# A change to a kernel

A Trainium2 kernel in raw Bass. Each change is traced through the code before it is run; then its result is given, and at the end why.

## The inputs

From the reference program:

~~~python
D_MODEL = 1024
BATCH = 1
SEQ = 512
DEPTH = 2
DEC_BATCH = 8
DEC_SEQ = 4
PAST_LEN = 256
PAGE_SIZE = 128
N_A = DEPTH // 2
N_B = DEPTH - N_A
RWKV_HEAD_DIM = 64
RWKV_HEADS = D_MODEL // RWKV_HEAD_DIM
DECAY_LORA = 64
AAA_LORA = 64
MV_LORA = 32
GATE_LORA = 160
NSA_HEADS = 16
NSA_KV_HEADS = 4
NSA_HEAD_DIM = D_MODEL // NSA_HEADS
NSA_GROUP = NSA_HEADS // NSA_KV_HEADS
CMP_STRIDE = 16
CMP_LEN = 32
CMP_R = CMP_LEN // CMP_STRIDE
CMP_HIDDEN = 256
SEL_BLOCK = 64
SEL_TOP = 16
WINDOW = 512
Q_BLOCK = 64
N_GROUPS = 4
GROUP_EXPERTS = 4
N_EXPERTS = N_GROUPS * GROUP_EXPERTS
EXPERT_TOP = 2
EXPERT_FF = 512
NORM_EPS = 1e-6
LNX_EPS = 64e-5
NEG = -1e30
kernel_name = 'yoco_rwkv7_nsa_hmoe_step'
~~~

## The kernel

This version passes the check below. Parts that the changes do not touch are left out, as marked.

~~~python
import concourse.bass as bass
from concourse import mybir
from contextlib import ExitStack
F32 = mybir.dt.float32
I32 = mybir.dt.int32
ALU = mybir.AluOpType
ACT = mybir.ActivationFunctionType
AX = mybir.AxisListType
D = 1024
KT = D // 128
SEQ = 512
DB, DS = 8, 4
NS = DB * DS
T = SEQ + NS
# ... lines 15 to 17 left out
CH = 64
NCH = SEQ // CH
NQ = NCH // 2
G, HD, NH, HG = 4, 64, 16, 4
# ... lines 22 to 31 left out
def allocate(nc, ctx, io):
    B = Bufs()
    def sb(stack, name, shape, dt=F32):
        return stack.enter_context(nc.sbuf_tensor(name, shape, dt))
    B.ident = sb(ctx, "ident", [128, 128])
    B.ones = sb(ctx, "ones", [128, 128])
    B.upper = sb(ctx, "upper", [128, 128])
    B.zeros = sb(ctx, "zeros", [128, 256])
    B.idx = sb(ctx, "idx", [128, 16])
    B.pairs = [sb(ctx, f"pairs{l}", [128, 1], I32) for l in range(2)]
    B.eps_rms = sb(ctx, "eps_rms", [128, 1])
    B.eps_lnx = sb(ctx, "eps_lnx", [128, 1])
    B.xT = sb(ctx, "xT", [128, KT, T])
    B.fT = sb(ctx, "fT", [128, KT, T])
    B.vT = sb(ctx, "vT", [128, 5, 128])
    B.modT = sb(ctx, "modT", [128, 112, NC])
    B.coef = sb(ctx, "coef", [128, KT, NC])
    B.rstd = sb(ctx, "rstd", [128, T])
    B.tmp_s = sb(ctx, "tmp_s", [128, 2, NS])
    rw = ExitStack()
    B.blk_ones = sb(rw, "blk_ones", [128, 128])
    B.up2 = sb(rw, "up2", [128, 2, CH])
    B.low = sb(rw, "low", [128, CH])
    B.up16 = sb(rw, "up16", [128, CH])
    B.low16 = sb(rw, "low16", [128, CH])
    B.offu = {m: sb(rw, f"offu{m}", [128, CH]) for m in (16, 32)}
    B.id64 = sb(rw, "id64", [128, CH])
    B.s_up2 = sb(rw, "s_up2", [128, 2, NS])
    B.row_sel = sb(rw, "row_sel", [128, DB])
    B.row_v = sb(rw, "row_v", [128, 1])
    B.half_cols = sb(rw, "half_cols", [128, 4, KT])
    B.seg_start = sb(rw, "seg_start", [128, T])
    B.head_in = sb(rw, "head_in", [128, PAIRS, 16])
    B.mixed = sb(rw, "mixed", [128, D])
    B.mixed2 = sb(rw, "mixed2", [128, T])
    B.head_out, B.g2b = B.mixed[0:16].rearrange("k (p m) -> k p m", p=PAIRS), B.mixed[32:64]
    B.kinv, B.hg2 = B.mixed2[0:16], B.mixed2[32:64]
    B.fac = sb(rw, "fac", [128, PAIRS, NCH])
    B.facs = sb(rw, "facs", [128, PAIRS, DB])
    B.rkv = [sb(rw, f"rkv{i}", [128, KT, T]) for i in range(3)]
    B.hwa = sb(rw, "hwa", [128, T])
    B.hw, B.ha = B.hwa[0:64], B.hwa[64:128]
    B.hg = sb(rw, "hg", [128, T])
    B.wa2 = sb(rw, "wa2", [128, D])
    B.w2, B.a2 = B.wa2[0:64], B.wa2[64:128]
    B.g2 = sb(rw, "g2", [128, D])
    st = ExitStack()
    B.xt = sb(st, "xt", [128, 5, D])
    B.vs = sb(st, "vs", [128, 5, 128])
    B.low128 = sb(st, "low128", [128, 128])
    B.up128 = sb(st, "up128", [128, 2, 128])
    B.bm = {m: sb(st, f"bm{m}", [128, 128]) for m in (4, 16, 32)}
    B.cact = sb(st, "cact", [128, NC, KT])
    B.adaw = [sb(st, f"adaw{i}", [128, KT, 512]) for i in range(3)]
    B.adas = [sb(st, f"adas{i}", [NC, 512]) for i in range(2)]
    st.close()
    st = ExitStack()
    B.xx = sb(st, "xx", [128, KT, T])
    B.xm = [sb(st, f"xm{i}", [128, KT, T]) for i in range(2)]
    B.wp = [sb(st, f"wp{i}", [128, KT, 128]) for i in range(WP)]
    B.w1 = sb(st, "w1", [128, KT, 64])
    B.a1 = sb(st, "a1", [128, KT, 64])
    B.g1 = sb(st, "g1", [128, KT, 160])
    B.lasth = sb(st, "lasth", [128, NC, KT])
    B.lasto = sb(st, "lasto", [NC * KT, 128])
    st.close()
    st = ExitStack()
    B.p = {n: B.fT[:, i] for i, n in enumerate(("sg", "cum", "ta", "km", "kk", "e1", "e2", "en"))}
    B.AR = [sb(st, f"AR{i}", [128, 2, T]) for i in range(2)]
    B.BK = sb(st, "BK", [128, 2, T])
    B.tokV = [sb(st, f"tokV{i}", [128, NQ, 128]) for i in range(2)]
    B.tokk = [sb(st, f"tokk{i}", [128, NQ, 128]) for i in range(2)]
    B.tokb = [sb(st, f"tokb{i}", [128, NQ, 128]) for i in range(2)]
    B.AV = [sb(st, f"AV{i}", [128, NQ, 2, 2, HD]) for i in range(2)]
    B.U = sb(st, "U", [128, 2, NQ, CH])
# ... lines 107 to 112 stand in the diff
    B.Ak = sb(st, "Ak", [128, 2, NQ, CH])
    B.Rk = [sb(st, f"Rk{i}", [128, 2, NQ, CH]) for i in range(2)]
    B.WU = sb(st, "WU", [128, NQ, 2, 2, HD])
    B.At = sb(st, "At", [128, 2, NQ, HD])
    B.DB = sb(st, "DB", [128, 2, NQ, HD])
    B.RP = sb(st, "RP", [128, 2, NQ, CH])
    B.Y0 = sb(st, "Y0", [128, NQ, 2, HD])
    B.STh = sb(st, "STh", [128, NCH + 1, HD])
    B.yt = [sb(st, f"yt{i}", [128, 9, HD]) for i in range(2)]
    B.STs = [sb(st, f"STs{i}", [128, DB, HD]) for i in range(2)]
    B.stio = sb(st, "stio", [128, DB * 128])
    B.stin = B.stio[64:128].rearrange("i (b h j) -> i b h j", b=DB, h=2)
    B.stouts = B.stio[0:64].rearrange("i (b m) -> i b m", b=DB)
    B.stoutp = sb(st, "stoutp", [HD, 128])
    B.GT = sb(st, "GT", [128, 2, 64])
    B.XAR = sb(st, "XAR", [128, 2, 64])
    B.BKs = sb(st, "BKs", [128, HD])
    B.UV = sb(st, "UV", [128, HD])
    B.UVm = B.WU[:, 0:2].rearrange("p q h k j -> p (q h k) j")
    B.ysm = [sb(st, f"ysm{i}", [128, HD]) for i in range(2)]
    B.nmean = sb(st, "nmean", [128, 9])
    B.ssq = sb(st, "ssq", [128, 9])
    B.rstdy = sb(st, "rstdy", [128, 9])
    st.close()
# ... lines 137 to 139 left out
    B.ps = ctx.enter_context(nc.psum_tensor("bank", [128, 8, 512], F32))
    B.bank = [B.ps[:, i, :] for i in range(8)]
# ... lines 142 to 146 left out
    B.sem = sem
# ... lines 148 to 155 left out
def mod(B, layer, which):
    at = layer * 48 + which * KT
    return B.modT[:, at:at + KT, :]
def program(nc, io, out):
    ctx = ExitStack()
    with ctx:
        B = allocate(nc, ctx, io)
        S = B.sem
        block = ctx.enter_context(nc.Block())
        ident, bank = B.ident, B.bank
        @block.gpsimd
        def _(pool):
# ... lines 168 to 194 left out
            for h in range(2):
                keep(B.head_in[hs(h)], [[-2, PAIRS], [1, 16]], -h, 0, ALU.not_equal, 1.0)
# ... lines 197 to 199 left out
            link(pool.memset(B.seg_start[:, 0:SEQ:CH], 0.0))
# ... lines 201 to 361 left out
        def _(act):
            act.wait_ge(S("in_ev"), 1)
            act.activation(B.cact[:].rearrange("p n k -> p (n k)"), B.vT[:, 0, 0:72], ACT.Silu).then_inc(S("cact_ready"), 1)
            for j in range(28):
# ... lines 366 to 368 left out
                act.activation(B.adas[j % 2][:], bank[j % 2][0:NC, :], ACT.Copy).then_inc(S("ada_rows"), 1)
            act_norm(act, B, 0)
            act_scale(act, B, 0, mod(B, 0, 0))
            for n in range(56):
# ... lines 373 to 376 left out
                if n < 48:
                    s, m = n // 16, n % 16 // 2
                    ins = act.activation(B.rkv[s][:, m, half(h)], bank[rkv_bank(n)][:, 0:HALF], ACT.Copy)
                else:
                    dst, fn = [(B.hw, ACT.Tanh), (B.ha, ACT.Copy), (B.hg[:], ACT.Sigmoid), (B.hg2, ACT.Sigmoid)][(n - 48) // 2]
# ... lines 382 to 393 left out
        def _(dve):
            for g in range(11):
# ... lines 396 to 400 left out
                elif g == 1:
                    ins = dve.tensor_copy(B.vT[:, 4, 0:112], bank[1][:, 0:112])
                elif g < 10:
# ... lines 404 to 410 left out
            for h in range(2):
                r, c = at(h), at(h)
                dve.tensor_copy(B.up2[r], B.up128[r, :, c])
                dve.tensor_copy(B.low[r], B.low128[r, c])
                dve.tensor_copy(B.id64[r], ident[r, c])
# ... lines 416 to 419 left out
            for Q in range(4):
                r = slice(32 * Q, 32 * Q + 32)
                dve.tensor_tensor(B.s_up2[r], B.up128[r, :, r], B.bm[4][r, r].unsqueeze(1).to_broadcast([32, 2, 32]), ALU.mult)
# ... lines 423 to 430 left out
            for j in range(28):
                dve.wait_ge(S("ada_tr"), j + 1)
                bias = B.vT[:, 4, 4 * j:4 * j + 4].unsqueeze(2).to_broadcast([128, 4, NC])
# ... lines 434 to 442 left out
            hs = h[:, :, SEQ:T].rearrange("p k (b s) -> p k b s", s=DS)
            xs = B.xx[:, :, SEQ:T].rearrange("p k (b s) -> p k b s", s=DS)
            dve.tensor_tensor(xs[:, :, :, 1:DS], hs[:, :, :, 0:DS - 1], hs[:, :, :, 1:DS], ALU.subtract)
            dve.tensor_tensor(xs[:, :, :, 0], B.vT[:, 1, 0:64].rearrange("p (b k) -> p k b", k=KT), hs[:, :, :, 0], ALU.subtract)
            dve.tensor_copy(B.lasth[:, 0, :], h[:, :, SEQ - 1])
            dve.tensor_copy(B.lasth[:, 1:NC, :].rearrange("p n k -> p k n"), hs[:, :, :, DS - 1]).then_inc(S("lasth_ready"), 1)
# ... lines 449 to 467 left out
    S = B.sem
# ... lines 469 to 476 left out
    S = B.sem
# ... lines 478 to 483 left out
    S = B.sem
# ... lines 485 to 489 left out
def dve_norm(dve, B, n, i, gain, shift, scale):
    S = B.sem
    g = vec(B, gain)
    if scale is not None:
        dve.scalar_tensor_tensor(out=B.coef[:], in0=scale, scalar=1.0, in1=g.unsqueeze(2).to_broadcast([128, KT, NC]),
                                 op0=ALU.add, op1=ALU.mult)
    if n is not None:
# ... lines 497 to 499 left out
    if scale is None:
# ... lines 501 to 508 left out
    dve.tensor_tensor(fs, fs, B.coef[:, :, 1:NC].unsqueeze(3).to_broadcast([128, KT, DB, DS]), ALU.mult)
    dve.drain()
    dve.tensor_tensor(fs, fs, shift[:, :, 1:NC].unsqueeze(3).to_broadcast([128, KT, DB, DS]), ALU.add)
# ... lines 512 to 515 left out
UNITS4 = [(q, h, r) for q in range(NQ) for h in range(2) for r in range(2)]
TILES4 = [(h, r) for h in range(2) for r in range(2)]
def hs(h):
    return slice(h * HD, (h + 1) * HD)
def at(i, w=HD):
    return slice(i * w, (i + 1) * w)
def chunk(q, r):
    return slice((2 * q + r) * CH, (2 * q + r + 1) * CH)
# ... lines 524 to 554 left out
def dve_rwkv(dve, B):
    S = B.sem
# ... lines 557 to 561 left out
    for Q in (1, 3):
        r = slice(32 * Q, 32 * Q + 32)
        dve.tensor_copy(B.GT[r, :, 32:64], B.ident[r, r].unsqueeze(1).to_broadcast([32, 2, 32]))
# ... lines 565 to 582 left out
def pe_first(pe, B, a, c, d, s):
    S, bank, ident = B.sem, B.bank, B.ident
# ... lines 585 to 610 left out
    if prep and s == 4:
        pe.wait_ge(S("tok_ev"), 2 * a + 1)
        pe.wait_ge(S("prep_dve"), 6 * a + 6)
        for i in range(2):
            for q in range(NQ):
                mm = pe.transpose(bank[5 + i][:, at(q, 128)], B.BK[:, i, at(q, 128)], ident[:])
        mm.then_inc(S("tok_mm"), 1)
    if prep and s == 5:
        pe.wait_ge(S("gram_ev"), 3 * a + 1)
        for q, h, r in UNITS4:
            mm = pe.matmul(bank[5 + h][hs(r), at(q, 128)], B.BK[hs(h), 0, chunk(q, r)], B.AR[a % 2][hs(h), :, chunk(q, r)], start=True, stop=True)
            if q == NQ - 1:
                mm.then_inc(S("gram_mm"), 1)
    if prep and s == 6:
        pe.wait_ge(S("tail_act"), 2 * d + 2) if d >= 0 else pe.wait_ge(S("gram_ev"), 3 * a + 2)
        for q, h, r in UNITS4:
            mm = pe.matmul(bank[5 + h][hs(r), at(q)], B.AR[a % 2][hs(h), 0, chunk(q, r)], B.BK[hs(h), 1, chunk(q, r)], start=True, stop=True)
# ... lines 628 to 636 left out
def pe_second(pe, B, a, b, c, d, s):
    S, bank, ident = B.sem, B.bank, B.ident
# ... lines 639 to 645 left out
    if prep and s == 3:
        pe.wait_ge(S("prep_dve"), 6 * a + 4)
        pe.wait_ge(S("prep_dve"), 6 * a + 5)
        for i, src in enumerate([B.rkv[2][:, a], B.AR[a % 2][:, 0]]):
            for q in range(NQ):
                mm = pe.transpose(bank[5 + i][:, at(q, 128)], src[:, at(q, 128)], ident[:])
        mm.then_inc(S("tok_mm"), 1)
    if prep and s == 4:
        pe.wait_ge(S("tok_ev"), 2 * a + 2)
        for q, h, r in UNITS4:
            mm = pe.matmul(bank[5 + h][hs(r), at(q, 128)], B.BK[hs(h), 1, chunk(q, r)], B.AR[a % 2][hs(h), :, chunk(q, r)], start=True, stop=True)
            if q == NQ - 1:
                mm.then_inc(S("gram_mm"), 1)
    if 0 <= d < PAIRS and s == 5:
# ... lines 660 to 662 left out
            pe.wait_ge(S("st_out_s_ev"), min(b, PAIRS))
            pe.wait_ge(S("st_out_p_ev"), min(c, PAIRS))
        pe.wait_ge(S("tail_dve"), 2 * d + 2)
        for q in range(NQ):
            mm = pe.transpose(bank[5][:, at(q, 128)], B.yt[d % 2][:, 2 * q:2 * q + 2, :].rearrange("p h i -> p (h i)"), ident[:])
        mm.then_inc(S("tail_mm"), 1)
        for h in range(2):
            pe.matmul(bank[6][hs(h), 0:NS], B.yt[d % 2][hs(h), 8, :], ident[hs(h), 64 * h:64 * h + NS], start=True, stop=True).then_inc(S("tail_mm"), 1)
    if prep and s == 6:
        pe.wait_ge(S("gram_ev"), 3 * a + 3)
        pe.wait_ge(S("state_loaded"), 32 * (a + 1))
        for i in range(DB):
            mm = pe.transpose(bank[5][:, at(i)], B.stin[:, i].rearrange("i h j -> i (h j)"), ident[64:128, 64:128])
        mm.then_inc(S("st_in_mm"), 1)
    if s == 7:
        if 0 <= d < PAIRS:
            pe.wait_ge(S("pair_done"), d + 1)
        elif prep:
            pe.wait_ge(S("st_in"), a + 1)
        if 0 <= c < PAIRS:
            pe.wait_ge(S("chunk_ev"), 7 * (c + 1))
            pe.transpose(bank[5][0:HD, 0:128], B.STh[:, NCH], ident[:]).then_inc(S("st_out_p_mm"), 1)
        if 0 <= b < PAIRS:
            pe.wait_ge(S("samp_ev"), 8 * (b + 1))
            for i in range(DB):
# ... lines 688 to 694 stand in the diff
        pe.wait_ge(S("tok_ev"), 2 * (b + 1))
        if b >= 1:
            pe.wait_ge(S("inv_dve"), 7 * b)
    else:
        if s in (1, 2, 3):
            pe.wait_ge(S("inv_act"), 5 * b + s)
        if s in (5, 7):
# ... lines 702 to 748 stand in the diff
    if s == 0:
        pe.wait_ge(S("inv_dve"), 7 * (c + 1))
        pe.wait_ge(S("inv_act"), 5 * c + 1)
        if c >= 1:
            pe.wait_ge(S("post_dve"), 3 * c)
        for q, h, r in UNITS4:
            n = 2 * q + h
            mm = pe.matmul(bank[3 + n // 4][hs(r), at(n % 4, 128)], B.Tt[x][hs(r), h, q], B.AV[x][hs(r), q, h].rearrange("s k j -> s (k j)"),
                           start=True, stop=True)
            if n == 7:
                mm.then_inc(S("post_mm"), 1)
    if s == 1:
        pe.wait_ge(S("post_act"), 2 * c + 1)
        for q in range(NQ):
            for h, r in TILES4:
                pe.matmul(bank[3 + r][hs(h), at(q)], B.WU[hs(r), q, h, 0], B.tokb[x][hs(r), q, hs(h)], start=True, stop=True)
            for h, r in TILES4:
                pe.matmul(bank[3 + r][hs(h), at(NQ + q)], B.tokk[x][hs(r), q, hs(h)], B.tokV[x][hs(r), q, hs(h)], start=True, stop=False)
            for h, r in TILES4:
                mm = pe.matmul(bank[3 + r][hs(h), at(NQ + q)], B.tokb[x][hs(r), q, hs(h)], B.WU[hs(r), q, h, 1], start=False, stop=True)
                if q == NQ - 1:
                    mm.then_inc(S("post_mm"), 1)
    if s == 2:
        pe.wait_ge(S("post_dve"), 3 * c + 1)
        for q, h, r in UNITS4:
            mm = pe.matmul(bank[3 + r][hs(h), at(q)], B.WU[hs(r), q, h, 0], B.Rb[x][hs(r), h, q], start=True, stop=True)
            if q == NQ - 1:
                mm.then_inc(S("post_mm"), 1)
    if s == 3:
        pe.wait_ge(S("post_dve"), 3 * c + 2)
        pe_chunk(pe, B, c, 1)
        for q, h, r in UNITS4:
            o, p = bank[4][hs(r), at(2 * q + h)], hs(r)
            pe.matmul(o, B.Rk[x][p, h, q], B.tokV[x][p, q, hs(h)], start=True, stop=False)
# ... lines 783 to 787 left out
    if s == 7:
        pe.wait_ge(S("chunk_ev"), 7 * (c + 1))
        pe.wait_ge(S("post_act"), 2 * c + 2)
        for q, h, r in UNITS4:
            mm = pe.matmul(bank[3 + h][hs(r), at(q)], B.RP[hs(h), r, q], B.STh[hs(h), 2 * q + r], start=True, stop=True)
            if q == NQ - 1:
                mm.then_inc(S("post_mm"), 1)
def pe_chunk(pe, B, c, k):
    S = B.sem
    if k >= 2:
        pe.wait_ge(S("chunk_ev"), 7 * c + k - 1)
    for h in range(2):
        pe.matmul(B.bank[3][hs(h), 0:HD], B.At[hs(h), k % 2, k // 2], B.STh[hs(h), k], start=True, stop=True).then_inc(S("chunk_mm"), 1)
def dve_chunk(dve, B, c, k):
    S = B.sem
# ... lines 803 to 806 left out
def act_post(act, B, c, s):
    S = B.sem
    if s == 0:
        act.wait_ge(S("post_mm"), 16 * c + 2)
        act.activation(B.WU[:].rearrange("p q h k j -> p (q h k j)"), B.ps[:, 3:5, :].rearrange("p b n -> p (b n)"), ACT.Copy).then_inc(S("post_act"), 1)
    if s == 3:
        act.wait_ge(S("post_mm"), 16 * c + 12)
        act.activation(B.Y0[:].rearrange("p q h i -> p (q h i)"), B.bank[4], ACT.Copy).then_inc(S("post_act"), 1)
def dve_post(dve, B, c, s):
    S = B.sem
    x = c % 2
    pair = lambda lo: B.ps[:, 3:5, lo:lo + 256].rearrange("p r (q t) -> p r q t", q=NQ)
    if s == 1:
        dve.wait_ge(S("post_mm"), 16 * c + 6)
        dve.tensor_tensor(B.At[:].rearrange("p r q j -> p (r q) j"), B.ps[:, 3:5, 0:256].rearrange("p r (q j) -> p r q j", q=NQ),
                          B.id64[:].unsqueeze(1).to_broadcast([128, 8, HD]), ALU.add)
        fac = B.fac[:, c].rearrange("p (q r) -> p r q", r=2).unsqueeze(3).to_broadcast([128, 2, NQ, HD])
# ... lines 824 to 836 left out
def act_prep(act, B, a, s):
    S, P = B.sem, B.p
    both = lambda t: t.rearrange("p (h t) -> p h t", h=2)
    col = lambda i: B.half_cols[:, i, a:a + 1]
    if s == 0:
        act.wait_ge(S("prep_mm"), 4 * a + 1)
        act.activation(both(P["sg"]), B.ps[:, 5:7, 0:HALF], ACT.Tanh, bias=col(0), scale=0.5).then_inc(S("prep_act"), 1)
# ... lines 844 to 847 left out
        act.activation(both(P["ta"]), B.ps[:, 5:7, 0:HALF], ACT.Tanh, bias=col(1), scale=0.5).then_inc(S("prep_act"), 1)
        act.drain()
        act.activation(P["km"], P["ta"], ACT.Identity, bias=col(3), scale=col(2)).then_inc(S("prep_act"), 1)
    if s == 1:
# ... lines 852 to 855 left out
        act.activation(B.fac[:, a], P["cum"][:, CH - 1:SEQ:CH], ACT.Exp, scale=-LOG_RATE)
        act.activation(B.facs[:, a], P["cum"][:, SEQ + DS - 1:T:DS], ACT.Exp, scale=-LOG_RATE).then_inc(S("prep_act"), 1)
    if s == 3:
        act.wait_ge(S("tok_mm"), 2 * a + 1)
        act.activation(B.tokV[a % 2][:].rearrange("p q m -> p (q m)"), B.bank[5], ACT.Copy)
        act.activation(B.AV[a % 2][:, :, :, 0, :], B.bank[6].rearrange("p (q h j) -> p q h j", q=NQ, h=2), ACT.Copy).then_inc(S("tok_ev"), 1)
    if s == 4:
        act.wait_ge(S("tok_mm"), 2 * a + 2)
        act.activation(B.tokk[a % 2][:].rearrange("p q m -> p (q m)"), B.bank[5], ACT.Copy)
        act.activation(B.tokb[a % 2][:].rearrange("p q m -> p (q m)"), B.bank[6], ACT.Copy).then_inc(S("tok_ev"), 1)
    if s == 6:
        act.wait_ge(S("st_in_mm"), a + 1)
        act.activation(B.STs[a % 2][:].rearrange("p b i -> p (b i)"), B.bank[5], ACT.Copy).then_inc(S("st_in"), 1)
def dve_prep(dve, B, a, s):
    S, P, ps = B.sem, B.p, B.ps
    r, k, v = (B.rkv[i][:, a, :] for i in range(3))
    AR, BK = B.AR[a % 2], B.BK
    both = lambda t: t.rearrange("p (h t) -> p h t", h=2)
    n8 = lambda t: t[:].rearrange("p h q t -> p (h q) t")
    m8 = lambda m: m.unsqueeze(1).to_broadcast([128, 8, CH])
# ... lines 876 to 882 left out
    if s == 1:
        dve.wait_ge(S("prep_act"), 4 * a + 3)
        dve.tensor_tensor(P["km"], P["km"], k, ALU.mult)
        dve.scalar_tensor_tensor(out=P["ta"], in0=P["ta"], scalar=1.0, in1=P["kk"], op0=ALU.add, op1=ALU.mult)
        if a >= 1:
            dve.wait_ge(S("samp_mm"), 24 * (a - 1) + 12)
        dve.drain()
        dve.scalar_tensor_tensor(out=BK[:, 0, :], in0=r, scalar=vec(B, "r_k")[:, a:a + 1], in1=P["km"], op0=ALU.mult, op1=ALU.mult)\
           .then_inc(S("prep_dve"), 1)
        dve.wait_ge(S("prep_mm"), 4 * a + 3)
        dve.tensor_tensor(both(P["ta"]), ps[:, 5:7, 0:HALF], both(P["ta"]), ALU.mult).then_inc(S("prep_dve"), 1)
    if s == 2:
        dve.wait_ge(S("prep_mm"), 4 * a + 4)
        dve.tensor_tensor(both(k), ps[:, 5:7, 0:HALF], both(v), ALU.mult).then_inc(S("prep_dve"), 1)
        dve.wait_ge(S("prep_act"), 4 * a + 4)
        dve.drain()
        dve.tensor_tensor(AR[:, 0, :], P["kk"], P["e1"], ALU.mult)
        dve.tensor_tensor(AR[:, 1, :], r, P["e2"], ALU.mult).then_inc(S("prep_dve"), 1)
    if s == 3:
        dve.tensor_tensor(BK[:, 0, :], P["km"], P["en"], ALU.mult)
        dve.tensor_tensor(BK[:, 1, :], P["ta"], P["en"], ALU.mult).then_inc(S("prep_dve"), 1)
    if s == 4:
        dve.wait_ge(S("gram_mm"), 12 * a + 4)
        g = ps[:, 5:7, :].rearrange("p h (q k t) -> p h q k t", q=NQ, k=2)
        dve.tensor_tensor(n8(B.U), g[:, :, :, 0], m8(B.up16[:]), ALU.mult)
# ... lines 908 to 913 stand in the diff
        dve.tensor_tensor(n8(B.Rk[a % 2]), g[:, :, :, 1], m8(B.up2[:, 1]), ALU.mult).then_inc(S("gram_ev"), 1)
    if s == 6:
        dve.wait_ge(S("gram_mm"), 12 * a + 12)
        g = ps[:, 5:7, 0:256].rearrange("p h (q t) -> p h q t", q=NQ)
        dve.tensor_tensor(n8(B.L), g, m8(B.low[:]), ALU.mult)
        dve.tensor_tensor(n8(B.Lp), g, m8(B.low16[:]), ALU.mult).then_inc(S("gram_ev"), 1)
def act_tail(act, B, d, s):
    S, y = B.sem, B.yt[d % 2]
    if s == 4:
        act.wait_ge(S("tail_dve"), 2 * d + 1)
        act.activation(B.rstdy[:], B.ssq[:], ACT.Sqrt, bias=B.eps_lnx[:, 0:1], scale=1.0 / HD).then_inc(S("tail_act"), 1)
    if s == 6:
        act.wait_ge(S("tail_mm"), 4 * d + 3)
        f = y[:].rearrange("p g i -> p (g i)")
        w, b = vec(B, "lnx_w")[:, d:d + 1], vec(B, "lnx_b")[:, d:d + 1]
        act.activation(f[:, 0:SEQ], B.bank[5], ACT.Identity, bias=b, scale=w)
        act.activation(f[:, SEQ:T], B.bank[6][:, 0:NS], ACT.Identity, bias=b, scale=w).then_inc(S("tail_act"), 1)
def dve_tail(dve, B, d, s):
    S, y = B.sem, B.yt[d % 2]
    if s == 0:
        dve.drain()
        dve.tensor_reduce(B.nmean[:], y[:], AX.X, ALU.add)
        dve.drain()
        dve.tensor_scalar(B.nmean[:], B.nmean[:], -1.0 / HD, None, ALU.mult)
        dve.drain()
        dve.tensor_tensor(y[:], y[:], B.nmean[:].unsqueeze(2).to_broadcast([128, 9, HD]), ALU.add)
    if s == 3:
        dve.tensor_tensor(B.ysq[:], y[:], y[:], ALU.mult)
        dve.drain()
        dve.tensor_reduce(B.ssq[:], B.ysq[:], AX.X, ALU.add).then_inc(S("tail_dve"), 1)
    if s == 5:
# ... lines 945 to 947 left out
        dve.tensor_tensor(y[:], y[:], B.rstdy[:].unsqueeze(2).to_broadcast([128, 9, HD]), ALU.mult).then_inc(S("tail_dve"), 1)
# ... lines 949 to 956 left out
def pe_sample(pe, B, b, s):
    S, bank, ident = B.sem, B.bank, B.ident
    ps, AR = bank[7], B.AR[b % 2]
    if s == 0:
# ... lines 961 to 963 left out
        for kind in range(2):
            for h in range(2):
                x, o = B.BK[hs(h), 1 - kind, SEQ:T], ps[64 * h + 32 * kind:64 * h + 32 * kind + 32]
                pe.matmul(o[:, 0:64], x, AR[hs(h), :, SEQ:T], start=True, stop=True)
                pe.matmul(o[:, 64:128], x, ident[hs(h), hs(h)], start=True, stop=True).then_inc(S("samp_mm"), 2)
        for h in range(2):
            pe.matmul(ps[hs(h), 128:192], B.rkv[2][hs(h), b, T - 64:T], ident[hs(h), hs(h)], start=True, stop=True)
        for i in range(DB):
            for h in range(2):
                mm = pe.matmul(ps[hs(h), 192 + 8 * i:200 + 8 * i], B.STs[b % 2][hs(h), i], AR[hs(h), :, SEQ + DS * i:SEQ + DS * i + DS],
# ... lines 974 to 976 left out
    if 1 <= s <= 4:
        pe.wait_ge(S("samp_ev"), 8 * b + s)
        for h in range(2):
            pe.matmul(ps[hs(h), 0:HD], B.XAR[hs(h), 0], ident[hs(h), hs(h)], start=True, stop=False)
            pe.matmul(ps[hs(h), 0:HD], B.GT[hs(h), 0], B.UV[hs(h)], start=False, stop=True).then_inc(S("samp_mm"), 1)
    if s == 5:
        pe.wait_ge(S("samp_ev"), 8 * b + 6)
        for h in range(2):
            pe.matmul(ps[hs(h), :], B.BKs[hs(h)], B.UVm[hs(h)].rearrange("p b i -> p (b i)"), start=True, stop=True).then_inc(S("samp_mm"), 1)
    if s == 6:
        pe.wait_ge(S("samp_ev"), 8 * b + 7)
        for h in range(2):
            pe.matmul(ps[hs(h), 0:HD], B.XAR[hs(h), 1], ident[hs(h), hs(h)], start=True, stop=False)
            pe.matmul(ps[hs(h), 0:HD], B.GT[hs(h), 1], B.UV[hs(h)], start=False, stop=True).then_inc(S("samp_mm"), 1)
def dve_sample(dve, B, b, s):
    S, ps = B.sem, B.bank[7]
# ... lines 993 to 1002 left out
    if s == 4:
        dve.drain()
        dve.tensor_tensor(B.UVm, B.UV[:].unsqueeze(1).to_broadcast([128, DB, HD]), B.row_sel[:].unsqueeze(2).to_broadcast([128, DB, HD]),
                          ALU.mult).then_inc(S("samp_ev"), 1)
    if s == 5:
        st = B.STs[b % 2]
# ... lines 1009 to 1011 left out
        dve.tensor_tensor(st[:], st[:], B.facs[:, b].unsqueeze(2).to_broadcast([128, DB, HD]), ALU.mult).then_inc(S("samp_ev"), 1)
# ... lines 1013 to 1015 left out
def act_states(act, B, b, c):
    S = B.sem
    if 0 <= c < PAIRS:
# ... lines 1019 to 1021 left out
        act.activation(B.stoutp[:], B.bank[5][0:HD, 0:128], ACT.Copy).then_inc(S("st_out_p_ev"), 1)
    if 0 <= b < PAIRS:
# ... lines 1024 to 1026 left out
        act.activation(B.stio[0:64], B.ps[0:HD, 6:8, :].rearrange("p b n -> p (b n)"), ACT.Copy).then_inc(S("st_out_s_ev"), 1)
# ... lines 1028 to 1035 left out
DOWN_REST = [(0, 0, 0, 768, 256), (1, 0, 256, 768, 128), (1, 1, 0, 896, 128), (2, 1, 128, 768, 256)]
def cols(i):
    return slice(i * 128, min((i + 1) * 128, T))
def allocate_moe(nc, B, sb):
    B.x_slots = nc.dram_tensor("x_slots", [SLOTS * C, D], F32, kind="Internal").ap()
    B.y_slots = nc.dram_tensor("y_slots", [SLOTS * C, D], F32, kind="Internal").ap()
    st = ExitStack()
    B.wr = sb(st, "wr", [128, KT, 20])
    B.br = sb(st, "br", [128, 20])
    B.lg = sb(st, "lg", [128, 5, 20])
    B.rt = {n: sb(st, f"rt_{n}", [128, 5, w]) for n, w in
            dict(gmax=1, eg=4, sum=1, rem=1, gm=4, sel=16, ing=4, v1=1, v2=1, o1=4, o2=4, in2=4, ew=1, w1=1, w2=1, eqt=4,
                 m1=16, m2=16, m=16, before=16, place=16, t16=16, over=16, pos=2).items()}
    B.pos = sb(st, "pos", [128, 5, 2], I32)
    B.cnt = {n: sb(st, f"cnt_{n}", [128, 16]) for n in ("count", "extra", "a", "b", "t", "base")}
    B.row_ok = sb(st, "row_ok", [128, 1])
    B.cmp = sb(st, "cmp", [128, SLOTS, 16])
    B.slot_ef = sb(st, "slot_ef", [128, SLOTS])
    B.slot_e = sb(st, "slot_e", [128, SLOTS], I32)
    B.pairs_f = sb(st, "pairs_f", [128, 1])
    B.ga = [sb(st, f"ga{i}", [128, D]) for i in range(4)]
    B.xs = [sb(st, f"xs{i}", [C, D]) for i in range(2)]
    B.hs = sb(st, "hs", [NS, D])
    B.ys = [sb(st, f"ys{i}", [128, YW]) for i in range(2)]
    B.xsT = sb(st, "xsT", [128, KT, C])
    B.act = sb(st, "act", [128, 3, 128])
    B.actT = sb(st, "actT", [128, 3, 128])
    B.wg = [sb(st, f"wg{i}", [128, KT, FF]) for i in range(2)]
    B.wu = [sb(st, f"wu{i}", [128, KT, FF]) for i in range(2)]
    B.wd = [sb(st, f"wd{i}", [128, 4, D]) for i in range(2)]
    B.wo = [sb(st, f"wo{i}", [128, KT, 128]) for i in range(4)]
    B.htok = B.ga + [B.hs]
# ... lines 1068 to 1071 left out
    S = B.sem
# ... lines 1073 to 1079 left out
    S = B.sem
# ... lines 1081 to 1090 left out
def add_gated(dve, B, ps, h, gate, m):
    dst = B.xT[:, m, half(h)]
    w = HALF if h == 0 else HALF - NS
    if h:
        dve.tensor_tensor(B.tmp_s[:, m % 2].rearrange("p (b s) -> p b s", s=DS), ps[:, w:HALF].rearrange("p (b s) -> p b s", s=DS),
                          gate[:, m, 1:NC].unsqueeze(2).to_broadcast([128, DB, DS]), ALU.mult)
# ... lines 1097 to 1100 left out
    S = B.sem
# ... lines 1102 to 1104 left out
def pool_zero_slots(pool, B):
    S = B.sem
    pool.wait_ge(S("last_ev"), 1)
    for rows in (B.x_slots, B.y_slots):
        for q in range(ZPARTS):
            n = min(128, SLOTS * C - q * 128)
            dst = rows[q * 128:q * 128 + n].rearrange("p (a c) -> p a c", c=256)
            pool.dma_start(dst, B.zeros[0:n].unsqueeze(1).to_broadcast([n, D // 256, 256])).then_inc(S("slots_zero"), 16)
def pool_moe(pool, B, l, regs):
    S = B.sem
# ... lines 1115 to 1131 left out
def sp_moe(sp, B, io, l, regs):
    S = B.sem
# ... lines 1134 to 1137 left out
    for src, n, w in [("moe_b_grp", 0, 4), ("moe_b_exp", 4, 16)]:
        sp.dma_start(B.br[:, n:n + w], io[src][l].rearrange("(a n) -> a n", a=1).to_broadcast([128, w])).then_inc(S("router_loaded"), 16)
# ... lines 1140 to 1157 left out
    with sp.Fori(1, regs[l] + 1) as t:
        for i in range(2):
            slot = 2 * t + i
            last = (t - 1 + before(regs, l)) * 2 + i
            e = sp.value_load(B.slot_e[0:1, bass.ds(slot, 1)], min_val=0, max_val=E_N - 1)
            sp.wait_ge(S("x_tr"), last * 2 + 2)
            load_tokens(i, slot)
            sp.wait_ge(S("up_mm"), last * 4 + 4)
            load_gate_up(i, e)
            sp.wait_ge(S("downa_mm"), last * 4 + 4)
            sp.wait_ge(S("downb_mm"), last * 4 + 4)
# ... lines 1169 to 1172 left out
def pe_moe(pe, B, l, regs):
    S, bank, R = B.sem, B.bank, B.rt
# ... lines 1175 to 1193 left out
        mm = pe.matmul(bank[2][:, 80:96], B.ones[:], m[:, 4], start=q == 0, stop=q == 1)
# ... lines 1195 to 1216 left out
    def down(w):
        for step in range(8):
# ... lines 1219 to 1223 left out
            for m in (2 * step, 2 * step + 1):
                q, b2, at, col, n = DOWN_REST[m // 4]
                k = m % 4
                mm = pe.matmul(bank[4 + b2][96:128, at:at + n], act_piece(k, q), w[:, k, col:col + n], start=k == 0, stop=k == 3)
# ... lines 1228 to 1231 left out
    def slot(i, t, first, last):
# ... lines 1233 to 1238 left out
        if not last:
# ... lines 1240 to 1244 left out
        if not last:
# ... lines 1246 to 1265 left out
def act_moe(act, B, l, regs):
    S, bank, R = B.sem, B.bank, B.rt
    def keep_tokens(q):
# ... lines 1269 to 1272 left out
        act.activation(dst, src, ACT.Copy).then_inc(S("h_ev"), 1)
# ... lines 1274 to 1283 left out
    def keep_turned(s):
        act.wait_ge(S("x_tr"), s * 2 + 2)
        act.activation(B.xsT[:, 4:8], bank[7][:, 0:4 * C].rearrange("p (k c) -> p k c", k=4), ACT.Copy).then_inc(S("xt_ev"), 1)
    def slot(i, t, first, last):
# ... lines 1288 to 1291 left out
        if not last:
            keep_turned(s + 1)
        act.wait_ge(S("at_mm"), s + 1)
        act.activation(B.actT[:, 0:2].rearrange("p c t -> p (c t)"), bank[2][:, 0:256], ACT.Copy).then_inc(S("at_ev"), 1)
# ... lines 1296 to 1298 left out
        act.activation(B.ys[i][:, 384:YW], bank[5][:, 0:384], ACT.Copy).then_inc(S("ys_ev"), 1)
# ... lines 1300 to 1314 left out
def first_max(dve, R, value, top, out, n):
    dve.tensor_tensor(R["eqt"][:, :, 0:n], value, top[:].to_broadcast([128, 5, n]), ALU.is_equal)
# ... lines 1317 to 1323 left out
def dve_moe(dve, B, l, regs):
    S, bank, R, N = B.sem, B.bank, B.rt, B.cnt
# ... lines 1326 to 1333 left out
    tt(B.lg[:, 0:4], bank[2][:, 0:80].rearrange("p (t c) -> p t c", t=4), B.br[:].unsqueeze(1).to_broadcast([128, 4, 20]), ALU.add)
    tt(B.lg[0:NS, 4], bank[2][0:NS, 80:100], B.br[0:NS], ALU.add)
    dve.drain()
    dve.tensor_reduce(R["gmax"][:], B.lg[:, :, 0:4], AX.X, ALU.max)
    dve.drain()
    tt(R["eg"][:], B.lg[:, :, 0:4], R["gmax"][:].to_broadcast([128, 5, 4]), ALU.subtract).then_inc(S("route_step"), 1)
    first_max(dve, R, B.lg[:, :, 0:4], R["gmax"], R["gm"], 4)
    tt(R["sel"][:].rearrange("p t (g e) -> p t g e", g=4), B.lg[:, :, 4:20].rearrange("p t (g e) -> p t g e", g=4),
       R["gm"][:].unsqueeze(3).to_broadcast([128, 5, 4, 4]), ALU.mult)
    dve.drain()
    dve.tensor_reduce(R["ing"][:], R["sel"][:].rearrange("p t (g e) -> p t e g", g=4), AX.X, ALU.add)
    dve.drain()
    dve.tensor_reduce(R["v1"][:], R["ing"][:], AX.X, ALU.max)
# ... lines 1347 to 1350 left out
    dve.tensor_reduce(R["v2"][:], R["in2"][:], AX.X, ALU.max)
# ... lines 1352 to 1354 left out
    for m, o in [("m1", "o1"), ("m2", "o2")]:
        tt(R[m][:].rearrange("p t (g e) -> p t g e", g=4), R["gm"][:].unsqueeze(3).to_broadcast([128, 5, 4, 4]),
           R[o][:].unsqueeze(2).to_broadcast([128, 5, 4, 4]), ALU.mult)
# ... lines 1358 to 1367 left out
    dve.tensor_reduce(R["sum"][:], R["eg"][:], AX.X, ALU.add)
# ... lines 1369 to 1388 left out
    for d in (1, 2, 4, 8):
# ... lines 1390 to 1392 left out
        src, dst = dst, N["b"] if dst is N["a"] else N["a"]
# ... lines 1394 to 1397 left out
    tt(B.cmp[:, 0:n], upto[:].unsqueeze(1).to_broadcast([128, n, 16]), B.idx[:, 0:n].unsqueeze(2).to_broadcast([128, n, 16]), ALU.is_le)
    tt(N["base"][:], upto[:], N["extra"][:], ALU.subtract)
    dve.scalar_tensor_tensor(out=N["t"][:], in0=B.idx[:, 0:16], scalar=2.0, in1=over.to_broadcast([128, 16]), op0=ALU.mult, op1=ALU.is_lt)
    dve.drain()
    dve.tensor_reduce(B.slot_ef[:, 16:SLOTS], B.cmp[:, 0:n], AX.X, ALU.add)
    dve.tensor_reduce(B.pairs_f[:], N["t"][:], AX.X, ALU.add)
# ... lines 1404 to 1412 left out
    tt(R["place"][:], R["over"][:], N["base"][:].unsqueeze(1).to_broadcast([128, 5, 16]), ALU.mult)
    dve.drain()
    tt(R["place"][:], R["place"][:], B.idx[:, 0:16].unsqueeze(1).to_broadcast([128, 5, 16]), ALU.add)
# ... lines 1416 to 1419 left out
    for j, m in enumerate(["m1", "m2"]):
        tt(R["t16"][:], R["place"][:], R[m][:], ALU.mult)
        dve.drain()
        dve.tensor_reduce(R["pos"][:, :, j:j + 1], R["t16"][:], AX.X, ALU.add)
# ... lines 1424 to 1431 left out
    def slot(i, t, first, last):
# ... lines 1433 to 1438 left out
        if not last:
# ... lines 1440 to 1449 left out
    for t in range(6):
# ... lines 1451 to 1457 left out
        if t >= 1:
            for h in range(2):
# ... lines 1460 to 1467 left out
                else:
                    for k in range(4):
                        tmp = B.tmp_s[:, k % 2]
                        tt(tmp.rearrange("p (b s) -> p b s", s=DS), ps[:, k * 128:k * 128 + NS].rearrange("p (b s) -> p b s", s=DS),
                           gate[:, 4 * h + k, 1:NC].unsqueeze(2).to_broadcast([128, DB, DS]), ALU.mult)
# ... lines 1473 to 1477 left out
NCP, NCS = 31, 15
NCK = DB * NCS
# ... lines 1480 to 1520 left out
    B.kvtok = sb(kv, "kvtok", [128, 5, 1536])
    B.kT = sb(kv, "kT", [128, 2, 2, T])
    B.kcT = sb(kv, "kcT", [128, 2, NCK + NCP])
    B.vcs = sb(kv, "vcs", [NCK, G, HD])
    B.vcp = sb(kv, "vcp", [NCP, G, HD])
    B.tab = sb(kv, "tab", [128, TABLE_W])
    B.pages = sb(kv, "pages", [1, 16], I32)
    B.pbr = sb(kv, "pbr", [36, 128])
    B.pbT = sb(kv, "pbT", [128, 36])
    B.posb = sb(kv, "posb", [128, 4])
    B.cw2 = sb(kv, "cw2", [128, 2, 2, HD])
    past = ExitStack()
    B.cs = sb(past, "cs", [128, 8, 16, HD])
    st = ExitStack()
    B.wkv = sb(st, "wkv", [128, KT, 1536])
    st.close()
    st = ExitStack()
    B.cp = sb(st, "cp", [64, G, 16, HD])
    B.kvT = sb(st, "kvT", [128, G, 8, 160])
    B.cw1 = sb(st, "cw1", [128, 16, 256])
    B.hid = sb(st, "hid", [128, 2, CK])
    st.close()
    past.close()
    B.kTs = sb(kv, "kTs", [128, 2, 2, DB, PAST])
    B.vp = sb(kv, "vp", [128, 2, 16, 256])
    B.qT = sb(kv, "qT", [128, KT, T])
    B.gates = sb(kv, "gates", [128, 5, 48])
    B.gs = sb(kv, "gs", [128, 2, G, 3])
    B.gtmp = sb(kv, "gtmp", [128, 2, 48])
    B.qs = sb(kv, "qs", [128, 2, DB, 32])
    st = ExitStack()
    B.kp = sb(st, "kp", [128, 16, 256])
    B.wq = [sb(st, f"wq{i}", [128, KT, 128]) for i in range(2)]
# ... lines 1554 to 1632 left out
def pe_kv(pe, B):
# ... lines 1634 to 1645 left out
    for n in range(4):
        br, gp = n // 2, n % 2
        at = (2 + 2 * br) * 256 + gp * 128
        for t in range(4):
            mm = pe.transpose(bank[n][:, t * 128:(t + 1) * 128], B.kvtok[:, t, at:at + 128], ident[:])
        mm.then_inc(S("in_tr"), 1)
    for n in range(4):
        at = (2 + 2 * (n // 2)) * 256 + n % 2 * 128
        pe.transpose(bank[4][:, n * NS:(n + 1) * NS], B.kvtok[0:NS, 4, at:at + 128], ident[0:NS, 0:NS])
# ... lines 1655 to 1658 left out
    for z in range(2):
# ... lines 1660 to 1691 left out
        for g in range(G):
            r, gp = gslice(g)
            for part, w in [(0, NCK), (1, NCP)]:
                at = g * NCK if part == 0 else 4 * NCK + g * NCP
                for m in range(2):
                    if z == 0:
                        o = bank[5][r, gp * 151 + part * NCK:gp * 151 + part * NCK + w]
                        mm = pe.matmul(o, B.cw2[:, z, m, :], B.hid[:, m, at:at + w], start=m == 0, stop=m == 1)
                    else:
                        mm = pe.matmul(bank[5 + part][0:w, g * HD:(g + 1) * HD], B.hid[:, m, at:at + w], B.cw2[:, z, m, :],
# ... lines 1702 to 1737 left out
UNITS = [(h, i) for h in range(NH) for i in range(4)]
SUNITS = [(bq, g) for bq in range(2) for g in range(G)]
# ... lines 1740 to 1744 left out
def pe_attend(pe, B):
    S, bank, ident = B.sem, B.bank, B.ident
    U = len(UNITS)
# ... lines 1748 to 1795 left out
    for s in range(U + 3):
        if s < U:
# ... lines 1798 to 1800 left out
        if s >= 2 and s - 2 < U:
# ... lines 1802 to 1849 left out
    U = len(SUNITS)
    for s in range(U + 3):
        if s < U:
            s_scores(s)
        if s >= 2 and s - 2 < U:
# ... lines 1855 to 1860 left out
def act_kv(act, B):
    S, bank = B.sem, B.bank
    for n in range(15):
        act.wait_ge(S("kv_mm"), n + 1)
        rows = TT[n // 3][1]
        act.activation(B.kvtok[0:rows, n // 3, n % 3 * 512:n % 3 * 512 + 512], bank[n % 8][0:rows, :], ACT.Copy).then_inc(S("kv_ev"), 1)
# ... lines 1867 to 1876 left out
    for n in range(16):
# ... lines 1878 to 1880 left out
        act.activation(B.qT[:, n // 2, half(n % 2)], bank[n % 8][:, 0:HALF], ACT.Copy, scale=HD ** -0.5).then_inc(S("q_ev"), 1)
# ... lines 1882 to 1884 left out
    U = len(UNITS)
    for s in range(U + 2):
        if s % 4 == 3 and s > 4:
            act_store_head(act, B, s // 4 - 1)
        if s < U:
# ... lines 1890 to 1899 left out
        if s >= 2:
# ... lines 1901 to 1905 left out
            for br in range(2):
                ins = act.activation(B.PT[x][:, br, 0:128 * (i + 1)], bank[4 + br][:, 0:128 * (i + 1)], ACT.Copy)
            ins.then_inc(S("pt_ev"), 1)
            if i == 0:
                act.wait_ge(S("ptc_tr"), h + 1)
                act.activation(B.PTc[h % 2][:], bank[6][0:NCP, :], ACT.Copy).then_inc(S("ptc_ev"), 1)
    act_store_head(act, B, NH - 1)
    U = len(SUNITS)
    for s in range(U + 2):
        if s < U:
# ... lines 1916 to 1921 left out
        if s >= 2:
# ... lines 1923 to 1926 left out
            for br in range(2):
                act.activation(PT[:, br, 0:256], bank[4 + br][:, 0:256], ACT.Copy)
                ins = act.activation(PT[0:NS, br, 256:384], bank[4 + br][0:NS, 256:384], ACT.Copy)
            act.activation(PT[0:NCK, 0, 384:512], bank[4][0:NCK, 384:512], ACT.Copy).then_inc(S("pt_ev"), 1)
def act_store_head(act, B, h):
# ... lines 1932 to 1934 left out
    act.activation(B.fT[r, j, 0:SEQ], B.bank[7][r, :], ACT.Copy).then_inc(S("o_ev"), 1)
def dve_kv(dve, B):
# ... lines 1937 to 1976 left out
    sel = table(B, "head_sel").unsqueeze(1).unsqueeze(3).to_broadcast([128, G, HG, 3])
# ... lines 1978 to 1981 left out
    for bq in range(2):
        ins = dve.tensor_reduce(B.gs[:, bq], B.gtmp[:, bq].rearrange("p (g h c) -> p g c h", g=G, h=HG), AX.X, ALU.add)
    ins.then_inc(S("gs_ready"), 1)
    dve_attend(dve, B)
def dve_attend(dve, B):
    S, bank = B.sem, B.bank
    U = len(UNITS)
    a0 = TABLE["dist_p"][0]
    for s in range(U + 1):
        if s < U:
# ... lines 1992 to 2000 left out
            dve.tensor_reduce(B.nm[x][:, 0:2], B.sc[s % 3][:, :, 0:nk], AX.X, ALU.max, negate=True).then_inc(S("sc_ready"), 1)
            if i == 0:
# ... lines 2003 to 2009 left out
                dve.tensor_reduce(B.nmc[:], C[:], AX.X, ALU.max)
                dve.drain()
                dve.tensor_tensor(C[:], C[:], B.nmc[:].unsqueeze(2).to_broadcast([128, 4, NCP]), ALU.subtract).then_inc(S("scc_ready"), 1)
        if s >= 1:
# ... lines 2014 to 2024 left out
            if i == 0:
                C = B.scc[h % 2]
                dve.wait_ge(S("expc_done"), h + 1)
                dve.tensor_reduce(B.smc[:], C[:], AX.X, ALU.add)
# ... lines 2029 to 2035 left out
                dve.tensor_tensor(C[:], C[:], B.smc[:].unsqueeze(2).to_broadcast([128, 4, NCP]), ALU.mult).then_inc(S("pc_ready"), 1)
    U = len(SUNITS)
# ... lines 2038 to 2040 left out
    for s in range(U + 3):
        if s < U:
# ... lines 2043 to 2053 left out
            for q, col in [(0, 1), (1, 2), (2, 0)]:
                ins = dve.tensor_reduce(B.nm[x][:, col:col + 1], P[q], AX.X, ALU.max, negate=True)
            ins.then_inc(S("sc_ready"), 1)
        if s >= 1 and s - 1 < U:
# ... lines 2058 to 2123 left out
def act_rest(nc, act, B, io, out):
# ... lines 2125 to 2136 left out
    for n in range(10):
        act.wait_ge(S("y_tr"), 20 + n + 1)
        rows = TT[n // 2][1]
        act.activation(B.ytok[0:rows, n // 2, n % 2 * 512:n % 2 * 512 + 512], B.bank[n % 8][0:rows, :], ACT.Copy).then_inc(S("y_ev_out"), 1)
# ... lines 2141 to 2162 left out
def kernel(**inputs):
# ... lines 2164 to 2169 left out
    for name, value in inputs.items():
# ... lines 2171 to 2174 left out
        io[name] = nc.dram_tensor(f"in_{name}_dram", a.shape, _mybir.dt.from_np(a.dtype), kind="ExternalInput").ap()
    arrays["in_table_dram"] = shape_table()
    io["table"] = nc.dram_tensor("in_table_dram", (128, TABLE_W), _mybir.dt.float32, kind="ExternalInput").ap()
    for name, shape in _OUTS:
        out[name] = nc.dram_tensor(f"out_{name}_dram", shape, _mybir.dt.float32, kind="ExternalOutput").ap()
# ... lines 2180 to 2182 left out
~~~

## The check

Each version is built for the chip and then run in the instruction-level simulator with its race detector on. The run must end, and the outputs must be finite and agree with the reference within bounds. A version can fail by a data race, a semaphore race, a deadlock, NaN or inf, wrong values, a read of memory that it has not written, or a refusal by the build. The simulator fills memory that was never written with NaN and refuses most reads of bytes that still belong to an earlier tile.

## Change 1, to the kernel above

~~~diff
--- before.py
+++ after.py
@@ -107,6 +107,7 @@
     B.Lp = sb(st, "Lp", [128, 2, NQ, CH])
     B.L = sb(st, "L", [128, 2, NQ, CH])
     B.Tt = [sb(st, f"Tt{i}", [128, 2, NQ, CH]) for i in range(2)]
+    B.TF = sb(st, "TF", [128, NQ, CH])
     B.ysq = sb(st, "ysq", [128, 9, HD])
     B.X, B.Ti = [B.p[n][:, 0:SEQ].rearrange("p (h q t) -> p h q t", h=2, q=NQ) for n in ("e1", "e2")]
     B.Rb = [sb(st, f"Rb{i}", [128, 2, NQ, CH]) for i in range(2)]
@@ -688,7 +689,7 @@
                 mm = pe.transpose(bank[6 + i // 4][0:HD, at(i % 4, 128)], B.STs[b % 2][:, i], ident[:])
             mm.then_inc(S("st_out_s_mm"), 1)
 def pe_inverse(pe, B, b, s):
-    S, bank = B.sem, B.bank
+    S, bank, ident = B.sem, B.bank, B.ident
     U, L, Lp, Tt, X, Ti = B.U, B.L, B.Lp, B.Tt[b % 2], B.X, B.Ti
     if s == 0:
         pe.wait_ge(S("gram_ev"), 3 * (b + 1))
@@ -702,47 +703,102 @@
             pe.wait_ge(S("inv_act"), 5 * b + (s + 3) // 2)
         if s >= 2:
             pe.wait_ge(S("inv_dve"), 7 * b + s - 1)
-    for q, h, r in UNITS4:
-        p, i = hs(r), at(h * NQ + q)
-        if s <= 2:
-            if s < 2:
-                pe.matmul(bank[0][p, i], Lp[p, h, q], U[p, h, q], start=True, stop=True)
-            mm = pe.matmul(bank[2][p, i], U[p, h, q], Lp[p, h, q], start=True, stop=True)
-        if s == 0:
-            mm = pe.matmul(bank[1][p, i], B.Ak[p, h, q], B.tokV[b % 2][p, q, hs(h)], start=True, stop=True)
-        if s in (1, 2, 3):
-            mm = pe.matmul(bank[1][p, i], Lp[p, h, q], Tt[p, h, q], start=True, stop=True)
-        if s in (4, 6):
-            pe.matmul(bank[0][p, i], Tt[p, h, q], B.ident[p, p], start=True, stop=True)
-            mm = pe.matmul(bank[1][p, i], L[p, h, q], Tt[p, h, q], start=True, stop=True)
-        if s in (5, 7):
-            mm = pe.matmul(bank[2][p, i], Ti[p, h, q], X[p, h, q], start=True, stop=True)
-        if q == NQ - 1 and h == 1:
-            mm.then_inc(S("inv_mm"), 1)
+    flip = s % 2
+    def product(kind, h, q, r):
+        side = r if h == 0 or flip == 0 else 1 - r
+        p, o = hs(side), hs(r if h == 0 or flip else 1 - r)
+        both = bank[h][o, at(q)]
+        other = bank[2][o, at(h * NQ + q)]
+        if kind == "u":
+            return pe.matmul(both, Lp[p, h, q], U[p, h, q], start=True, stop=True)
+        if kind == "l":
+            return pe.matmul(bank[h][o, at(NQ + q)], U[p, h, q], Lp[p, h, q], start=True, stop=True)
+        if kind == "v":
+            return pe.matmul(bank[2][hs(r), at(h * NQ + q)], B.Ak[hs(r), h, q], B.tokV[b % 2][hs(r), q, hs(h)], start=True, stop=True)
+        if kind == "i":
+            return pe.matmul(both, Tt[p, h, q], ident[p, p], start=True, stop=True)
+        if kind == "x":
+            return pe.matmul(other, L[p, h, q], Tt[p, h, q], start=True, stop=True)
+        if s == 1:
+            return pe.matmul(other, Lp[p, h, q], (Tt[p, 0, q], B.TF[p, q])[h], start=True, stop=True)
+        if s in (2, 3):
+            t = other if s == 2 else both
+            pe.matmul(t, Lp[p, h, q], Tt[p, h, q], start=True, stop=False)
+            return pe.matmul(t, ident[p, p], Tt[p, h, q], start=False, stop=True)
+        return pe.matmul(both, Ti[p, h, q], X[p, h, q], start=True, stop=True)
+    def first_half(other, filler):
+        for q in range(NQ):
+            for r in range(2):
+                mm = product(other, 0, q, r)
+                if q == NQ - 1:
+                    mm.then_inc(S("inv_half"), 1)
+            for r in range(2):
+                product(filler, 1, q, r)
+    def second_half(other, filler, ahead):
+        for q in range(ahead):
+            for r in range(2):
+                product(filler, 0, q, r)
+        pe.wait_ge(S("inv_half"), 8 * b + {1: 2, 2: 4, 4: 6, 6: 8}[s])
+        for q in range(NQ):
+            if q + ahead < NQ:
+                for r in range(2):
+                    product(filler, 0, q + ahead, r)
+            for r in range(2):
+                mm = product(other, 1, q, r)
+                if q == NQ - 1:
+                    mm.then_inc(S("inv_mm"), 1)
+    def all_tiles(kinds, last):
+        for kind in kinds:
+            for q, h, r in UNITS4:
+                mm = product(kind, h, q, r)
+                if last and kind == kinds[-1] and q == NQ - 1 and h == 1:
+                    mm.then_inc(S("inv_mm"), 1)
+    if s == 0:
+        all_tiles(("u", "l", "v"), True)
+    elif s == 1:
+        first_half("t", "u")
+        all_tiles(("l",), False)
+        second_half("t", "u", 0)
+    elif s == 2:
+        first_half("t", "l")
+        second_half("t", "l", 2)
+    elif s in (4, 6):
+        first_half("x", "i")
+        second_half("x", "i", 2)
+    else:
+        all_tiles(("t",), True)
 def act_inverse(act, B, b, s):
     S, bank = B.sem, B.bank
-    flat = lambda t: t.rearrange("p h q t -> p (h q t)")
+    flat = lambda t: t.rearrange("p h q t -> p h (q t)")
     if s in (0, 1, 2, 4, 6):
         act.wait_ge(S("inv_mm"), 16 * b + 2 * s + 2)
         if s < 2:
-            act.activation(flat(B.U[:]), bank[0], ACT.Copy)
+            act.activation(flat(B.U[:]), B.ps[:, 0:2, 0:256], ACT.Copy)
         if s == 0:
-            act.activation(B.AV[b % 2][:, :, :, 1, :], bank[1].rearrange("p (h q i) -> p q h i", h=2, q=NQ), ACT.Copy)
-        act.activation(flat(B.Lp[:] if s <= 2 else B.Ti), bank[2 if s <= 2 else 0], ACT.Copy).then_inc(S("inv_act"), 1)
+            act.activation(B.AV[b % 2][:, :, :, 1, :], bank[2].rearrange("p (h q i) -> p q h i", h=2, q=NQ), ACT.Copy)
+        if s <= 2:
+            act.activation(flat(B.Lp[:]), B.ps[:, 0:2, 256:512], ACT.Copy).then_inc(S("inv_act"), 1)
+        else:
+            act.activation(flat(B.Ti), B.ps[:, 0:2, 0:256], ACT.Copy).then_inc(S("inv_act"), 1)
 def dve_inverse(dve, B, b, s):
     S, bank = B.sem, B.bank
-    quad = lambda i: bank[i].rearrange("p (h q t) -> p h q t", h=2, q=NQ)
     Tt = B.Tt[b % 2]
+    half_banks = B.ps[:, 0:2, 0:256].rearrange("p h (q t) -> p h q t", q=NQ)
+    quad = bank[2].rearrange("p (h q t) -> p h q t", h=2, q=NQ)
     if s:
         dve.wait_ge(S("inv_mm"), 16 * b + 2 * s + 2)
-    if s in (1, 2, 3):
-        dve.tensor_tensor(Tt[:], quad(1), Tt[:], ALU.add).then_inc(S("inv_dve"), 1)
+    if s == 1:
+        dve.tensor_tensor(Tt[:], quad, Tt[:], ALU.add).then_inc(S("inv_dve"), 1)
+    if s == 2:
+        dve.tensor_copy(Tt[:], quad).then_inc(S("inv_dve"), 1)
+    if s == 3:
+        dve.tensor_copy(Tt[:], half_banks).then_inc(S("inv_dve"), 1)
     if s in (4, 6):
         m = B.offu[16 if s == 4 else 32]
-        dve.tensor_tensor(B.X.rearrange("p h q t -> p (h q) t"), bank[1].rearrange("p (n t) -> p n t", t=CH),
+        dve.tensor_tensor(B.X.rearrange("p h q t -> p (h q) t"), bank[2].rearrange("p (n t) -> p n t", t=CH),
                           m[:].unsqueeze(1).to_broadcast([128, 8, CH]), ALU.mult).then_inc(S("inv_dve"), 1)
     if s in (5, 7):
-        dve.tensor_tensor(Tt[:], quad(2), Tt[:], ALU.add).then_inc(S("inv_dve"), 1)
+        dve.tensor_tensor(Tt[:], half_banks, Tt[:], ALU.add).then_inc(S("inv_dve"), 1)
 def pe_post(pe, B, c, s):
     S, bank = B.sem, B.bank
     x = c % 2
@@ -908,6 +964,8 @@
         dve.tensor_tensor(n8(B.Rb[a % 2]), g[:, :, :, 1], m8(B.up2[:, 1]), ALU.mult).then_inc(S("gram_ev"), 1)
     if s == 5:
         dve.tensor_tensor(n8(B.Tt[a % 2]), n8(B.U), m8(B.id64[:]), ALU.add)
+        for r in range(2):
+            dve.tensor_tensor(B.TF[hs(r)], B.U[hs(1 - r), 1], B.id64[hs(1 - r)].unsqueeze(1).to_broadcast([HD, NQ, CH]), ALU.add)
         dve.wait_ge(S("gram_mm"), 12 * a + 8)
         g = ps[:, 5:7, :].rearrange("p h (q k t) -> p h q k t", q=NQ, k=2)
         dve.tensor_tensor(n8(B.Ak), g[:, :, :, 0], m8(B.up2[:, 0]), ALU.mult)
~~~

### Trace

1. Hunks in order.
 - `allocate`: adds `TF`, [128, NQ, CH] fp32, 1024 bytes per partition.
 - `pe_inverse` header: adds `ident`.
 - `pe_inverse` body: `product` places h=0 units on (rows r, columns r) and h=1 units on crossed halves. Banks 0 and 1 hold h=0 and h=1, bank 2 holds "other". A new semaphore `inv_half` appears, waited on by PE itself.
 - `act_inverse`: reads `B.ps[:, 0:2, 0:256]`, `[..., 256:512]` and bank 2.
 - `dve_inverse`: s=1, 5, 7 add, s=2 and 3 copy; sources are bank 2 or `half_banks`.
 - `dve_prep` s=5: two ops write `TF`.

2. Space. The outer stack sums to 46768 bytes (`xT` and `fT` 17408 each, `modT` 112·9·4=4032). The `rw` stack sums to 77220 (`rkv` 52224). The recurrence stack before the change sums to 86380. Total 210368; with `TF` 211392. The Trainium skill's SBUF page gives about 208 KiB usable, 212992. About 1600 bytes remain, enough for padding of the few small tensors. It fits.

3. Where does an h=1 unit live? With s even, `flip`=0: p=hs(r), o=hs(1-r). With s odd: side=1-r, p=hs(1-r), o=hs(r). So each even step moves h=1 data to the other half and each odd step moves it back.
 - s=0: U and Lp leave crossed. "v" names hs(r) on both sides, so AV stays in place.
 - s=1: Lp, U crossed in, straight out. `Tt` was not moved, so the moving operand must be a crossed copy: `B.TF[p, q]`, p=hs(1-r). `dve_prep` writes `TF[hs(r)]` from `U[hs(1-r), 1]`, so unit r sits at hs(1-r). The product lands at hs(r), and `quad + Tt` matches.
 - s=2: straight in, crossed out. `ident[p, p]` times `Tt` adds the old value, so `tensor_copy` leaves Tt complete and crossed.
 - s=3: Lp and Tt crossed in, straight out, into `both`, which `half_banks` reads.
 - s=4, 6: `L`, never moved, and Tt straight in; X and Ti crossed.
 - s=5, 7: Ti, X crossed in, straight out, added to straight Tt.
 Tt is straight for `pe_post`. The masks `offu` and `id64` are taken with both halves alike, as the earlier code used them over r.

4. Layouts. For s=0: u at `at(q)` (0:256) and l at `at(NQ + q)` (256:512) of bank h. ACT reads `[:, 0:2, 0:256]` to U and `256:512` to Lp, both [128, 2, 256]. Bank 2 uses `at(h * NQ + q)`, matching `(h q i)` for AV and `(h q t)` for `quad`. These agree.

5. Accumulation. Each t group at s=2 and 3 is `start=True` directly followed by `start=False` on the same address and tile. A later `start=True` clears bits in the bank and quadrant, but only after the earlier pair is done. No two groups are open together.

6. Do two row tiles write one bank and quadrant at once? The PSUM page says that is not allowed without synchronisation. Bank 0 always gets row half = column half. Bank 1 always gets row half opposite to column half. Bank 2 gets h=0 straight and h=1 crossed, a real hazard at s=1, 2, 4, 6. For b=0: 2, 4, 6, 8; b=1: 10..16; b=7: 58..64. Four steps of two make 8 per pair, so each count is exact. Between the halves only banks 0 and 1 are written. The wait closes it.

7. Counts on `inv_mm`: each of the eight steps gives two (q=3, h=1, r=0 and 1), 16 per pair, matching `16 * b + 2 * s + 2`. `inv_act` increments once for s=0, 1, 2, 4, 6, five. `inv_dve` seven. No cycle: the wait on `inv_half` needs only products already issued.

8. Reuse of banks. s=1 writes bank 2 after `inv_act` 5b+1, AV having been read. s=2 writes bank halves after 5b+2 and bank 2 after `inv_dve` 7b+1. s=3 writes banks 0 and 1 after 5b+3. s=4 waits `inv_dve` 7b+3, which covers the DVE read of banks 0 and 1. s=5 waits 5b+4 and 7b+4. ACT and DVE at s=1, 2, 4, 6 read disjoint banks (0 and 1 against 2). No conflict found.

9. `TF` life. It is single, written at prep s=5 for pair a. PE reads it at inverse s=1 behind the `gram_ev` `3 * (b + 1)` wait made at s=0, and the later DVE increments follow those writes. Overwriting for the next pair follows `dve_inverse` s=1, whose `inv_mm` wait shows the old read done, provided the stages run in s order; the driver lines are left out. `U` is overwritten by ACT only after `inv_mm` of s=0, so after `TF` was made. Both DVE inputs start at hs(1-r), the same quadrant; only the output is shifted, and the printed rule restricts inputs only.

10. At s=3, 5, 7 only h=1 products signal, while DVE also reads bank 0 from h=0 products just before. At s=0 crossed u and l are followed by signals from straight "v". Gram and post products in the older code signal all four tiles, so the convention differs here. The TensorE page states that matmuls start and complete in program order across tiles, and that one increment on the last suffices. On that statement the order holds; a detector that treats tiles as independent would object.

11. Does `inv_half` exist? `S` takes names; its definition is left out, so nothing printed decides against it.

12. Forecast: the half swap, the counts and the bank reuse all close. The riskiest access is the read of bank 0 after an increment carried only by h=1 tiles, closed by program-order completion; next is the bank 2 switch between row tiles, closed by the `inv_half` wait. The residual risk is a race report on the first of these. A pass is expected.

Verdict before the run: it passes the check (chance of passing: 66 in 100).

### Result

The version passed the check. It also gave the right result on a Trainium2 chip.

## Why change 1 passed

A near version failed with a data race:

~~~text
PsumBankConflict: PSUM bank conflict (core 0): PE WRITE(bank) and the earlier PE WRITE(bank) both use PSUM bank 2, partitions 0-31, and nothing orders them: the earlier instruction is PE instruction #1033 and engine PE is only synchronized with PE instructions through #992. PSUM collision: two Tensor Engine matmuls from different row tiles (stationary operands at SBUF partitions 0 and 64, tiling mode 64x64) write the same PSUM bank quadrant (partitions 0-63 and 0-63) without ordering. The PE array runs different row tiles of one tiling mode concurrently; on trn2 this is NRT error 1004 (PSUM_COLLISION) at 4 or more fp32 columns per matmul and silently wrong sums at 1-2 columns.
[cut]
~~~

From that version to this one (the hunks that bear on the fault; one other is left out):

~~~diff
--- before.py
+++ after.py
@@ -728,18 +727,45 @@
             return pe.matmul(t, ident[p, p], Tt[p, h, q], start=False, stop=True)
         return pe.matmul(both, Ti[p, h, q], X[p, h, q], start=True, stop=True)
-    kinds = INV_ORDER[s]
-    if s == 1:
-        phases = [(("t", 0), ("u", 1)), (("l", 0), ("l", 1)), (("t", 1), ("u", 0))]
-    elif s in (2, 4, 6):
-        phases = [((kinds[0], 0), (kinds[1], 1)), ((kinds[1], 0), (kinds[0], 1))]
+    def first_half(other, filler):
+        for q in range(NQ):
+            for r in range(2):
+                mm = product(other, 0, q, r)
+                if q == NQ - 1:
+                    mm.then_inc(S("inv_half"), 1)
+            for r in range(2):
+                product(filler, 1, q, r)
+    def second_half(other, filler, ahead):
+        for q in range(ahead):
+            for r in range(2):
+                product(filler, 0, q, r)
+        pe.wait_ge(S("inv_half"), 8 * b + {1: 2, 2: 4, 4: 6, 6: 8}[s])
+        for q in range(NQ):
+            if q + ahead < NQ:
+                for r in range(2):
+                    product(filler, 0, q + ahead, r)
+            for r in range(2):
+                mm = product(other, 1, q, r)
+                if q == NQ - 1:
+                    mm.then_inc(S("inv_mm"), 1)
+    def all_tiles(kinds, last):
+        for kind in kinds:
+            for q, h, r in UNITS4:
+                mm = product(kind, h, q, r)
+                if last and kind == kinds[-1] and q == NQ - 1 and h == 1:
+                    mm.then_inc(S("inv_mm"), 1)
+    if s == 0:
+        all_tiles(("u", "l", "v"), True)
+    elif s == 1:
+        first_half("t", "u")
+        all_tiles(("l",), False)
+        second_half("t", "u", 0)
+    elif s == 2:
+        first_half("t", "l")
+        second_half("t", "l", 2)
+    elif s in (4, 6):
+        first_half("x", "i")
+        second_half("x", "i", 2)
     else:
-        phases = [((k, 0), (k, 1)) for k in kinds]
-    for phase in phases:
-        for q in range(NQ):
-            for kind, h in phase:
-                for r in range(2):
-                    mm = product(kind, h, q, r)
-                if phase is phases[-1] and q == NQ - 1:
-                    mm.then_inc(S("inv_mm"), 1)
+        all_tiles(("t",), True)
 def act_inverse(act, B, b, s):
     S, bank = B.sem, B.bank
~~~

The likeliest break is bank 2. At s = 1, 2, 4 and 6 its h=0 products have stationary and output in the same half, since `side` is `r` and `o` is `hs(r)`. Its h=1 products cross halves. For output partitions 0-63, the h=0 stationary starts at partition 0 and the h=1 stationary at 64: two row tiles, one bank, one quadrant.

The line that keeps it right is `pe.wait_ge(S("inv_half"), 8 * b + {1: 2, 2: 4, 4: 6, 6: 8}[s])`, placed before the first h=1 write to bank 2. `first_half` increments twice at its last q, once per r, so four such steps make 8 per pair and each threshold is exact. Fillers go only to banks 0 and 1, each with one fixed placement. Waits on `inv_act` and `inv_dve` order each step against the previous reads.

The near version ran its products as `phases` with no increment or wait between them. Its message reports bank 2, stationaries at partitions 0 and 64, with #1033 covered only through #992. It does not name the step; the pair is likely the h=0 and h=1 "other" products.

The TensorE page's in-order completion did not excuse the near version in the checker.

The trace in hindsight. Step 6 decided it: two increments per step, eight per pair, exact thresholds and the `inv_half` wait before the first h=1 write to bank 2 (the h=1 fillers go to bank 1 before it). The space sums of step 2 recount to 210368 and 211392 bytes.

Step 10 is false in "Gram and post products in the older code signal all four tiles": post s=0 increments only at `n == 7`, twice, and uses just two tiles.

Step 9 leaned on the unseen driver and step 11 on the unseen definition of `S`; the pass settles both for this version. It also settles step 10's doubt: reads of bank 0 behind increments carried by h=1 products raised no report, and the chip gave the right result.

To carry over. When matmuls are moved so that row halves and output halves differ, list for each PSUM bank and quadrant which stationary halves write it. Where two do, look for a completion wait between the two groups, because issue order alone was refused here.
